# Two-layer gated convolution and grouped attention block with final normalisation

A Trainium2 kernel in raw Bass, and a series of changes to it. Each change is traced through the code, then its result is given.

Weight slabs stream through `raw` by DMA from SP. ACT rounds each half-slab into `w_hi`, Pool (DVE for the QKV stream) subtracts it to make `w_lo`, and PE multiplies the parts into PSUM. Layer A forms a gated product, convolves it with 31 taps in PSUM accumulators that ACT seeds and DVE continues, normalises, gates and projects back onto `x_sb`. Layer B transposes `x_sb`, splits it into `act_a` and `act_b`, and loops over 16 heads of attention in three groups before an output projection and a final normalisation. Many buffers share bytes with earlier ones, and counting semaphores such as `mm_done`, `hi_done`, `lo_dve`, `x1_added` and `tap_done` order the engines.

## The inputs

The reference program's inputs, by name, type and shape:

~~~text
x: float32 [1, 256, 2048]
a_norm: float32 [1, 2048]
a_w_in: float32 [1, 2048, 6144]
a_conv_w: float32 [1, 31, 2048]
a_conv_b: float32 [1, 2048]
a_ln_g: float32 [1, 2048]
a_ln_b: float32 [1, 2048]
a_w_out: float32 [1, 2048, 2048]
kv_norm: float32 [2048]
w_kv: float32 [2048, 12288]
b_norm: float32 [1, 2048]
b_w_in: float32 [1, 2048, 8192]
b_w_out: float32 [1, 2048, 2048]
rel_bias: float32 [32, 16]
final_norm: float32 [2048]
~~~

## The kernel

This version passes the check below. Parts that the changes do not touch are left out, as marked.

~~~python
import math
from contextlib import ExitStack
import concourse.bass as bass
from concourse import mybir
import numpy as np
F32 = mybir.dt.float32
F32R = mybir.dt.float32r
ALU = mybir.AluOpType
ACT = mybir.ActivationFunctionType
AX = mybir.AxisListType
P = 128
S = 256
D = 2048
KT = D // P
TT = S // P
HEADS = D // P
GROUPS = ((128, 1), (512, 4), (2048, 16))
NG = len(GROUPS)
TAPS = 31
BUCKETS = 32
MAX_DISTANCE = 2048
EPS = 1e-6
MASKED = -1e30
SCALE = float(P) ** -0.5
SLAB = 2048
HALF = SLAB // 2
CHUNK = 512
CHUNKS = D // CHUNK
RKT = 4
BIAS_W = 2 * S
TAP_ROWS = 32
ROW_CONV_B, ROW_LN_G, ROW_LN_B, ROW_A_NORM, ROW_KV_NORM, ROW_B_NORM = range(TAP_ROWS, TAP_ROWS + 6)
ROWS = TAP_ROWS + 6
def tap_row(k):
    return k if k < TAP_ROWS // 2 else k + 1
class Stream:
    def __init__(self, base, count, per_turn, ring, half_ring, lo_base):
        self.base, self.count, self.per_turn = base, count, per_turn
        self.ring, self.half_ring, self.lo_base = ring, half_ring, lo_base
    def slot(self, j):
        return RAW_SLOTS - self.ring + j % self.ring
    def half_slot(self, half):
        return HALF_SLOTS - self.half_ring + half % self.half_ring
    def slabs_before(self, turn):
        return self.base + turn * self.per_turn
    def mm_halves(self, turn, half):
        return 2 * self.base + turn * (2 * self.per_turn) + (half + 1)
    def lo_halves(self, turn, half):
        return self.lo_base + turn * (2 * self.per_turn) + (half + 1)
RAW_SLOTS, HALF_SLOTS = 5, 5
U_RING = 4
PAIR_TAPS = 28
SEEDED_FROM = 2
ACC_BANKS = (4, 5, 7)
MEAN_SLAB, SQUARE_SLOT, VAR_SLAB, STD_SLOT = 7, 10, 10, 12
SPREAD = 8
Y_LOOP_SLABS = (4, 11, 14)
PART = KT * S
AB = Stream(0, 2 * KT, 4, 4, 4, 0)
ZS = Stream(AB.base + AB.count, KT, 4, 4, 4, AB.lo_base + 2 * AB.count)
A_OUT = Stream(ZS.base + ZS.count, CHUNKS * KT // RKT, KT // RKT, 4, 4, ZS.lo_base + 2 * ZS.count)
QKV = Stream(A_OUT.base + A_OUT.count, HEADS * (3 * NG + 1), 3 * NG + 1, 5, 5, 0)
B_OUT = Stream(QKV.base + QKV.count, A_OUT.count, A_OUT.per_turn, 4, 4, A_OUT.lo_base + 2 * A_OUT.count)
def fills(stream, slot):
    n = 0
    for s in (AB, ZS, A_OUT, QKV, B_OUT):
        if s is stream:
            return n
        if slot >= RAW_SLOTS - s.ring:
            n += s.count // s.ring
def positive(eng, sem, value):
    if not isinstance(value, int) or value > 0:
        eng.wait_ge(sem, value)
def build(nc, x, a_norm, a_w_in, a_conv_w, a_conv_b, a_ln_g, a_ln_b, a_w_out, kv_norm, w_kv, b_norm,
          b_w_in, b_w_out, rel_bias, final_norm, bucket_rows, out):
    ctx = ExitStack()
    with ctx:
        def sb(name, shape, dt=F32):
            return ctx.enter_context(nc.sbuf_tensor(name, shape, dt))
        def shared(*tensors):
            with ExitStack() as early:
                return [early.enter_context(nc.sbuf_tensor(n, s, d)) for n, s, d in tensors]
        def sem(name):
            return ctx.enter_context(nc.semaphore(name))
        raw = sb("raw", [P, RAW_SLOTS, SLAB])
        w_hi = sb("w_hi", [P, HALF_SLOTS, HALF], F32R)
        w_lo = sb("w_lo", [P, HALF_SLOTS, HALF], F32R)
        ident = sb("ident", [P, P])
        mean_w = sb("mean_w", [P, P])
        param = sb("param", [P, KT, ROWS])
        stat = sb("stat", [P, 32])
        sb("gap_a", [P, 48])
        mem_a = sb("mem_a", [P, 2 * PART + 128], F32R)
        conv, gate = shared(("conv", [P, KT, S], F32), ("gate", [P, KT, S], F32))
        (param_rows,) = shared(("param_rows", [ROWS, D], F32))
        resid, gain_row = shared(("resid", [P, TT, D], F32), ("gain_row", [P, D], F32))
        mem_b = sb("mem_b", [P, 2 * PART + 128], F32R)
        sq_scrap = sb("sq_scrap", [P, CHUNK])
        r_row = sb("r_row", [P, S])
        rk_row = sb("rk_row", [P, S])
        sb("gap_y", [P, 80])
        (x_sb,) = shared(("x_sb", [P, TT, D], F32))
        y2 = sb("y2", [P, KT, S])
        (mem_y,) = shared(("mem_y", [P, 2 * PART], F32R))
        xn, u, b_sig, odd_taps, ch_sum, ln_std = shared(
            ("xn", [P, TT, D], F32), ("u", [P, U_RING, TAPS - 1 + S], F32), ("b_sig", [P, 2, S], F32),
            ("odd_taps", [P, S], F32), ("ch_sum", [P, 4, S], F32), ("ln_std", [P, S], F32))
        rows = y2[:, :, :].rearrange("p (t k) s -> p t (k s)", t=TT)
        squares = xn[:, :, :].rearrange("p t (b k s) -> p (t b) k s", b=2, s=S)
        q_t = sb("q_t", [P, NG, S])
        k_t = sb("k_t", [P, NG, S])
        v_t = sb("v_t", [P, NG, S])
        v_rows = sb("v_rows", [P, NG, TT, P])
        prob = sb("prob", [P, NG * 3 * P])
        prob_t = sb("prob_t", [P, NG, 3 * P])
        bias = sb("bias", [P, NG, S])
        z_t = sb("z_t", [P, S])
        z_tanh = sb("z_tanh", [P, S])
        z_gate = sb("z_gate", [P, S])
        diag = prob[:, 0:TT * P].rearrange("p (t k) -> p t k", t=TT)
        anti = prob[:, TT * P:2 * TT * P].rearrange("p (t k) -> p t k", t=TT)
        def act_a(kt, part):
            first = part * (PART + SPREAD) + kt * S
            return mem_a[:, first:first + S]
        def act_b(kt, part):
            first = part * (PART + SPREAD) + kt * S
            return mem_b[:, first:first + S]
        def y_in(kt, part):
            first = part * PART + kt * S
            return mem_y[:, first:first + S]
        def y2_in(kt, part):
            first = 80 + part * PART + kt * S
            return mem_a[:, first:first + S]
        bank = [ctx.enter_context(nc.psum_tensor(f"bank{i}", [P, 512], F32)) for i in range(8)]
        rel = raw[0:BUCKETS + 1, 0, NG * BIAS_W:NG * BIAS_W + HEADS]
        buckets = raw[0:BUCKETS + 1, 0, 0:NG * BIAS_W]
        bias_vec = gate[0:HEADS, 0:NG * BIAS_W // S, :].rearrange("p k s -> p (k s)")
        ln_rstd = bank[6][:, S:2 * S]
        y_stage = [bank[n][:, 0:S] for n in ACC_BANKS]
        bias_dram = nc.dram_tensor("bias_dram", [HEADS, NG * BIAS_W], F32, kind="Internal")
        resid_dram = nc.dram_tensor("resid_dram", [P, TT, D], F32, kind="Internal")
        raw_in = [sem(f"raw_in{i}") for i in range(RAW_SLOTS)]
        hi_done, lo_pool, lo_dve, mm_done = sem("hi_done"), sem("lo_pool"), sem("lo_dve"), sem("mm_done")
        x_in = [sem(f"x_in{t}") for t in range(TT)]
        rows_in, bias_in, consts, rel_mask = sem("rows_in"), sem("bias_in"), sem("consts"), sem("rel_mask")
# ... lines 146 to 154 left out
        seeded = sem("seeded")
        diag_ready, r_rows_made, r_rows_copied, v_scale_ready = (
            sem("diag_ready"), sem("r_rows_made"), sem("r_rows_copied"), sem("v_scale_ready"))
        b_gated, gate_ready = sem("b_gated"), sem("gate_ready")
        u_ready, tap_done = sem("u_ready"), sem("tap_done")
# ... lines 160 to 162 left out
        ln_scaled, swished, y_ready, y_hi, y_lo = (
            sem("ln_scaled"), sem("swished"), sem("y_ready"), sem("y_hi"), sem("y_lo"))
        x1_added, x1_squared, x1_summed, resid_stored = (
            sem("x1_added"), sem("x1_squared"), sem("x1_summed"), sem("resid_stored"))
        x1_std, x1_rstd, x1_turned = sem("x1_std"), sem("x1_rstd"), sem("x1_turned")
        kv_hi, kv_lo, qb_hi, qb_lo = sem("kv_hi"), sem("kv_lo"), sem("qb_hi"), sem("qb_lo")
# ... lines 169 to 192 left out
        def load_slab(sp, stream, turn, j, src):
            slot = stream.slot(j)
            if isinstance(turn, int) and turn == 0 and j < stream.ring:
                before = {id(AB): None, id(ZS): AB, id(A_OUT): ZS, id(QKV): A_OUT, id(B_OUT): QKV}[id(stream)]
                if before is not None:
                    last = 2 * (before.count + j - stream.ring + 1)
                    sp.wait_ge(lo_dve if before is QKV else lo_pool, before.lo_base + last)
            else:
                sp.wait_ge(lo_dve if stream is QKV else lo_pool,
                           stream.lo_halves(turn, 2 * (j - stream.ring) + 1))
            sp.dma_start(raw[:, slot, :], src).then_inc(raw_in[slot], 16)
        def split_hi(act, stream, turn, j, halves=(0, 1)):
            slot = stream.slot(j)
            loads = fills(stream, slot) + j // stream.ring + 1
            for half in (2 * j + n for n in halves):
                part = (half % 2) * HALF
                if half % 2 == 0:
                    act.wait_ge(raw_in[slot], 16 * (turn * (stream.per_turn // stream.ring) + loads))
                positive(act, mm_done, stream.mm_halves(turn, half - stream.half_ring))
                nc.scalar.activation(w_hi[:, stream.half_slot(half), :], raw[:, slot, part:part + HALF],
                                     ACT.Copy).then_inc(hi_done, 1)
        def split_lo(eng, stream, turn, j, done, halves=(0, 1)):
            slot = stream.slot(j)
            for half in (2 * j + n for n in halves):
                part = (half % 2) * HALF
                eng.wait_ge(hi_done, stream.mm_halves(turn, half))
                eng.tensor_tensor(w_lo[:, stream.half_slot(half), :], raw[:, slot, part:part + HALF],
                                  w_hi[:, stream.half_slot(half), :].bitcast(F32),
                                  ALU.subtract).then_inc(done, 1)
        def project(pe, stream, turn, j, dst, source, source_ready=None):
            for half in (2 * j, 2 * j + 1):
                project_tiles(pe, stream, turn, half, range(KT // 2), dst, source, source_ready).then_inc(mm_done, 1)
        def project_tiles(pe, stream, turn, half, tiles, dst, source, source_ready=None):
                slot = stream.half_slot(half)
                pe.wait_ge(lo_dve if stream is QKV else lo_pool, stream.lo_halves(turn, half))
                for k in tiles:
                    kt = (half % 2) * (KT // 2) + k
# ... lines 230 to 235 left out
                    mm = nc.tensor.matmul(dst[:, 0:S], wide_lo, source(kt, 0),
                                          start=False, stop=(kt == KT - 1))
                return mm
        def out_project(pe, stream, c, q, banks, source, ready):
            for half in (2 * q, 2 * q + 1):
                slot = stream.half_slot(half)
                pe.wait_ge(lo_pool, stream.lo_halves(c, half))
                for k in range(RKT // 2):
                    kt = half * (RKT // 2) + k
                    if ready is not None:
                        pe.wait_ge(ready, kt + 1)
                    wide_hi = w_hi[:, slot, k * CHUNK:(k + 1) * CHUNK]
                    wide_lo = w_lo[:, slot, k * CHUNK:(k + 1) * CHUNK]
                    for t in range(TT):
                        y_h, y_l = (source(kt, part)[:, t * P:(t + 1) * P] for part in (0, 1))
                        nc.tensor.matmul(banks[t][:, :], y_h, wide_hi, start=(kt == 0), stop=False)
                        nc.tensor.matmul(banks[t][:, :], y_h, wide_lo, start=False, stop=False)
                        mm = nc.tensor.matmul(banks[t][:, :], y_l, wide_hi, start=False, stop=(kt == KT - 1))
                mm.then_inc(mm_done, 1)
        def turned(kt):
            return bank[4 + 2 * (kt // RKT % 2) + kt % RKT // 2][:, (kt % 2) * S:(kt % 2 + 1) * S]
        def acc_of(c, k):
            return bank[ACC_BANKS[c % 3]][:, (k % 2) * S:(k % 2 + 1) * S]
        def taps_before(c):
            return sum(TAPS + 1 if n < SEEDED_FROM else TAPS - 1 for n in range(c))
        def out_project_last(pe, stream, banks, source, first_done):
            c, q = CHUNKS - 1, stream.per_turn - 1
            for t in range(TT):
                for half in (2 * q, 2 * q + 1):
                    slot = stream.half_slot(half)
                    if t == 0:
                        pe.wait_ge(lo_pool, stream.lo_halves(c, half))
                    for k in range(RKT // 2):
                        kt = half * (RKT // 2) + k
                        wide_hi = w_hi[:, slot, k * CHUNK:(k + 1) * CHUNK]
                        wide_lo = w_lo[:, slot, k * CHUNK:(k + 1) * CHUNK]
                        y_h, y_l = (source(kt, part)[:, t * P:(t + 1) * P] for part in (0, 1))
                        nc.tensor.matmul(banks[t][:, :], y_h, wide_hi, start=False, stop=False)
                        nc.tensor.matmul(banks[t][:, :], y_h, wide_lo, start=False, stop=False)
                        mm = nc.tensor.matmul(banks[t][:, :], y_l, wide_hi, start=False, stop=(kt == KT - 1))
                    if t == TT - 1:
                        mm.then_inc(mm_done, 1)
                if t == 0:
                    mm.then_inc(first_done, 1)
# ... lines 280 to 282 left out
        def out_slab(w, c, q):
            return w.rearrange("(kt p) n -> p kt n", p=P)[:, q * RKT:(q + 1) * RKT, c * CHUNK:(c + 1) * CHUNK]
        def head_slab(j, first_col):
            if j < 2 * NG:
                v, g = divmod(j, NG)
                return kv_cols[:, :, bass.ds(first_col + (2 * g + v) * D, P)]
            return q_cols[:, :, bass.ds(first_col + (j - 2 * NG) * D, P)]
        half_taps = TAP_ROWS // 2
        param_sources = ((0, a_conv_w[0, 0:half_taps, :]), (half_taps, a_conv_w[0, half_taps - 1:TAPS, :]),
# ... lines 292 to 296 left out
        def _(sp):
            x_rows = x.rearrange("b (t p) d -> p (b t) d", p=P)
            for t in range(TT):
                sp.dma_start(x_sb[:, t, :], x_rows[:, t, :]).then_inc(x_in[t], 16)
            for first, src in param_sources[:5]:
                sp.dma_start(param_rows[first:first + src.shape[0], :], src).then_inc(rows_in, 16)
            for j in range(2):
                load_slab(sp, AB, 0, j, w_in_cols[:, :, j * D:j * D + P])
# ... lines 305 to 314 left out
            sp.wait_ge(vec_copied, NG)
            sp.dma_start(bias_dram.ap(), bias_vec).then_inc(vec_stored, 16)
            with sp.Fori(1, KT // 4) as i:
                cols = [sp.snap(i * (4 * P) + 2 * D + j * P) for j in range(4)]
                for j in range(4):
                    load_slab(sp, ZS, i, j, w_in_cols[:, :, bass.ds(cols[j], P)])
            sp.wait_ge(vec_stored, 16)
            for c in range(CHUNKS):
                for q in range(A_OUT.per_turn):
                    load_slab(sp, A_OUT, c, q, out_slab(a_w_out[0], c, q))
            def load_bias(first):
                src = bass.AP(bias_dram, first, [[1, P], [BIAS_W, NG], [1, S]])
                sp.dma_start(bias[:, :, :], src).then_inc(bias_loaded, 16)
            for j in range(QKV.per_turn):
                load_slab(sp, QKV, 0, j, head_slab(j, 0))
                if j == 1:
                    sp.wait_ge(x1_added, TT * CHUNKS)
                    sp.dma_start(resid_dram.ap(), x_sb[:, :, :]).then_inc(resid_stored, 16)
            sp.wait_ge(mm_done, A_OUT.mm_halves(CHUNKS - 1, 2 * A_OUT.per_turn - 1))
            load_bias(P)
            with sp.Fori(1, HEADS) as h:
                col = sp.snap(h * P)
                cols = [sp.snap(col + (2 * (j % NG) + j // NG) * D) if j < 2 * NG
                        else sp.snap(col + (j - 2 * NG) * D) for j in range(QKV.per_turn)]
                first = sp.snap(h * (NG * BIAS_W) + P)
                for j in range(QKV.per_turn):
                    w = kv_cols if j < 2 * NG else q_cols
                    load_slab(sp, QKV, h, j, w[:, :, bass.ds(cols[j], P)])
                sp.wait_ge(bias_added, 3 * h)
                load_bias(first)
            for c in range(CHUNKS):
                for q in range(B_OUT.per_turn):
                    load_slab(sp, B_OUT, c, q, out_slab(b_w_out[0], c, q))
                    if (c, q) == (0, 1):
                        sp.wait_ge(mm_done, QKV.mm_halves(HEADS - 1, 2 * QKV.per_turn - 1))
                        sp.wait_ge(resid_stored, 16)
                        sp.dma_start(resid[:, :, :], resid_dram.ap()).then_inc(resid_in, 16)
                        sp.dma_start(gain_row[:, :], final_norm.rearrange("(a n) -> a n", a=1)
                                     .partition_broadcast(P)[:, 0, :]).then_inc(gain_in, 16)
            out_rows = out.rearrange("b (t p) d -> p (b t) d", p=P)
            for t in range(TT):
                for half in range(2):
                    cols = slice(half * (D // 2), (half + 1) * (D // 2))
                    if (t, half) == (1, 1):
                        sp.wait_ge(act_out_ready, 1)
# ... lines 360 to 364 left out
        def _(pool):
# ... lines 366 to 373 left out
            with pool.Fori(0, KT // 2) as i:
                for j in range(4):
                    split_lo(pool, AB, i, j, lo_pool)
            with pool.Fori(0, KT // 4) as i:
                for j in range(4):
                    split_lo(pool, ZS, i, j, lo_pool)
            with pool.Fori(0, CHUNKS) as c:
                for q in range(A_OUT.per_turn):
                    split_lo(pool, A_OUT, c, q, lo_pool)
            with pool.Fori(0, CHUNKS) as c:
                for q in range(B_OUT.per_turn):
                    split_lo(pool, B_OUT, c, q, lo_pool)
        @block.scalar
        def _(act):
            for first, src in param_sources[5:]:
                act.dma_start(param_rows[first:first + src.shape[0], :], src).then_inc(rows_in, 16)
            act.wait_ge(eps_set, 2)
            nc.scalar.activation(scrap, eps, ACT.Sqrt).then_inc(table_set, 1)
            for t in range(TT):
                act.wait_ge(x_in[t], 16)
                nc.scalar.activation(xn[:, t, :], x_sb[:, t, :], ACT.Square,
                                     accum_out=sq_sum[:, t:t + 1]).then_inc(x_squared, 1)
                act.wait_ge(x_squared, t + 1)
# ... lines 397 to 399 left out
            nc.scalar.activation(scrap, eps, ACT.Sigmoid).then_inc(table_set, 1)
            split_hi(act, AB, 0, 0)
            act.wait_ge(param_ready, 2)
            for kt in range(KT):
# ... lines 404 to 406 left out
                if kt in (9, 13):
                    split_hi(act, AB, 0, 1, halves=((kt - 9) // 4,))
            def gate_b(turn, n):
                act.wait_ge(mm_done, AB.mm_halves(turn, 4 * n + 3))
                positive(act, u_ready, 2 * turn + n - 1)
                nc.scalar.activation(b_sig[:, n, :], bank[2 * n + 1][:, 0:S], ACT.Sigmoid).then_inc(b_gated, 1)
            def gate_z(c):
                if c == 0:
                    act.wait_ge(vec_stored, 16)
                act.wait_ge(mm_done, ZS.mm_halves(c // 4, 2 * (c % 4) + 1))
                nc.scalar.activation(gate[:, c, :], bank[c % 4][:, 0:S], ACT.Silu).then_inc(gate_ready, 1)
            def seed_taps(c):
                act.wait_ge(u_ready, c + 1)
                positive(act, tap_done, taps_before(c - 2))
                for k in range(2):
                    acc, tap = acc_of(c, k), param[:, c, k:k + 1]
                    src = u[:, c % U_RING, k:k + S]
                    if k == 0:
                        nc.scalar.activation(acc, src, ACT.Identity, bias=param[:, c, ROW_CONV_B:ROW_CONV_B + 1],
                                             scale=tap).then_inc(seeded, 1)
                    else:
                        nc.scalar.activation(acc, src, ACT.Copy, scale=tap).then_inc(seeded, 1)
            for n in range(2, 2 * KT):
                split_hi(act, AB, n // 4, n % 4)
                if n >= 4 and n % 2 == 0:
                    c = n // 2 - 2
# ... lines 433 to 435 left out
            for n in range(KT):
                split_hi(act, ZS, n // 4, n % 4)
                if n in (0, 2):
                    gate_b(KT // 2 - 1, n // 2)
# ... lines 440 to 452 left out
            for kt in range(KT + 1):
# ... lines 454 to 463 left out
                if kt in Y_LOOP_SLABS:
                    j = Y_LOOP_SLABS.index(kt)
                    split_hi(act, A_OUT, 0, j)
                    gate_z(KT - 3 + j)
            def square_rows(c, t):
                cols = slice(c * CHUNK, (c + 1) * CHUNK)
                act.wait_ge(x1_added, TT * c + t + 1)
                positive(act, x1_squared, TT * c + t)
                nc.scalar.activation(sq_scrap[:, :], x_sb[:, t, cols], ACT.Square,
                                     accum_out=sq_part[:, t, c:c + 1]).then_inc(x1_squared, 1)
            def input_hi(c):
                act.wait_ge(x1_turned, c + 1)
                for kt in range(RKT * c, RKT * (c + 1)):
                    nc.scalar.activation(act_a(kt, 0)[:, ::-1], turned(kt), ACT.Copy,
                                         scale=param[:, kt, ROW_KV_NORM:ROW_KV_NORM + 1]).then_inc(kv_hi, 1)
                for kt in range(RKT * c, RKT * (c + 1)):
                    act.wait_ge(kv_lo, 2 * (kt // 2 + 1))
                    nc.scalar.activation(act_b(kt, 0), turned(kt), ACT.Copy,
                                         scale=param[:, kt, ROW_B_NORM:ROW_B_NORM + 1]).then_inc(qb_hi, 1)
            for n in range(3, A_OUT.count):
                c, q = divmod(n, A_OUT.per_turn)
                split_hi(act, A_OUT, c, q)
                if n == 3:
                    act.wait_ge(table_set, 2)
                    nc.scalar.activation(scrap, eps, ACT.Sqrt).then_inc(table_set, 1)
                if q == 2 and c > 0:
                    for t in range(TT):
                        square_rows(c - 1, t)
                if q == 3 and c > 0:
                    input_hi(c - 1)
            split_hi(act, QKV, 0, 0)
            split_hi(act, QKV, 0, 1, halves=(0,))
            for t in range(TT):
                square_rows(CHUNKS - 1, t)
            input_hi(CHUNKS - 1)
            for t in range(TT):
                act.wait_ge(x1_summed, t + 1)
                nc.scalar.activation(std[:, t:t + 1], sq_sum[:, t:t + 1], ACT.Sqrt, bias=eps,
                                     scale=1.0 / D).then_inc(x1_std, 1)
            split_hi(act, QKV, 0, 1, halves=(1,))
            act.wait_ge(v_scale_ready, 1)
            def copy_head(h, j):
                dst = [None, v_t, q_t][j // NG][:, j % NG, :]
                act.wait_ge(mm_done, QKV.mm_halves(h, 2 * j + 1))
                nc.scalar.activation(dst, bank[j % 2][:, 0:S], ACT.Copy).then_inc(vq_copied, 1)
            def tanh_gate(h):
                act.wait_ge(kz_copied, (h + 1) * (NG + 1))
                nc.scalar.activation(z_tanh[:, :], z_t[:, :], ACT.Tanh, scale=0.5).then_inc(z_tanh_ready, 1)
            def copy_v(h):
                act.wait_ge(v_turned, h + 1)
                for b, (g0, n) in enumerate(((0, 2), (2, 1))):
                    turned_v = bank[5 + b][:, 0:n * S].rearrange("p (g t d) -> p g t d", g=n, t=TT)
                    for t in range(TT):
                        nc.scalar.activation(v_rows[:, g0:g0 + n, t, :], turned_v[:, :, t, :], ACT.Copy,
                                             scale=v_scale[:, t:t + 1]).then_inc(v_copied, 1)
            def exps(h):
                act.wait_ge(max_ready, h + 1)
                nc.scalar.activation(prob[:, 0:NG * P], prob[:, 0:NG * P], ACT.Exp, bias=neg_max[:, 0:1],
                                     accum_out=den[:, 0:1]).then_inc(exp_done, 1)
                nc.scalar.activation(prob[:, NG * P:], prob[:, NG * P:], ACT.Exp, bias=neg_max[:, 1:2],
                                     accum_out=den[:, 1:2]).then_inc(exp_done, 1)
            def copy_probs(h):
                act.wait_ge(prob_turned, h + 1)
                for g in range(NG):
                    nc.scalar.activation(prob_t[:, g, :], bank[2 + g][:, 0:3 * P], ACT.Copy).then_inc(prob_copied, 1)
            for j in range(2, QKV.per_turn):
                split_hi(act, QKV, 0, j)
                if NG <= j - 2 < 3 * NG:
                    copy_head(0, j - 2)
                if j == 5:
                    act.wait_ge(table_set, 3)
                    nc.scalar.activation(scrap, eps, ACT.Exp).then_inc(table_set, 1)
            with act.Fori(1, HEADS) as h:
                for j in range(QKV.per_turn):
                    split_hi(act, QKV, h, j)
                    if j == 0:
                        copy_head(h - 1, QKV.per_turn - 2)
                    if NG <= j - 2 < 3 * NG:
                        copy_head(h, j - 2)
                    if j == 2:
                        copy_v(h - 1)
                        tanh_gate(h - 1)
                    if j == 3:
                        exps(h - 1)
                    if j == 6:
                        copy_probs(h - 1)
            last = HEADS - 1
            split_hi(act, B_OUT, 0, 0)
            copy_head(last, QKV.per_turn - 2)
            split_hi(act, B_OUT, 0, 1)
            act.wait_ge(y2_ready, last)
            for kt in range(last):
# ... lines 556 to 558 left out
            exps(last)
            split_hi(act, B_OUT, 0, 2)
            copy_probs(last)
            split_hi(act, B_OUT, 0, 3)
            act.wait_ge(y2_ready, HEADS)
            nc.scalar.activation(y2_in(last, 0), y2[:, last, :], ACT.Copy).then_inc(y2_hi, 1)
            def square_out(c, t):
                act.wait_ge(x2_added, TT * c + t + 1)
                if c > 0:
                    act.wait_ge(x2_squared, TT * (c - 1) + t + 1)
                nc.scalar.activation(bank[4 + t][:, :], resid[:, t, c * CHUNK:(c + 1) * CHUNK], ACT.Square,
                                     accum_out=sq_part[:, t, c:c + 1]).then_inc(x2_squared, 1)
            for n in range(B_OUT.per_turn, B_OUT.count):
                c, q = divmod(n, B_OUT.per_turn)
                split_hi(act, B_OUT, c, q)
                if n == B_OUT.per_turn:
                    act.wait_ge(table_set, 4)
# ... lines 576 to 589 left out
        def _(dve):
# ... lines 591 to 593 left out
            def scale_rows(t, std_sem, rstd_sem, normed_sem):
                dve.wait_ge(std_sem, t + 1)
                nc.vector.reciprocal(rstd[:, t:t + 1], std[:, t:t + 1]).then_inc(rstd_sem, 1)
                dve.wait_ge(rstd_sem, t + 1)
                for cols in (slice(0, D // 2), slice(D // 2, D)):
                    nc.vector.tensor_scalar(xn[:, t, cols], x_sb[:, t, cols], rstd[:, t:t + 1], None,
                                            ALU.mult).then_inc(normed_sem, 1)
            scale_rows(0, std_ready, rstd_ready, x_normed)
# ... lines 602 to 641 left out
            def taps_up_to(end):
                for n in range(done_taps[0], end):
                    c, k = n // TAPS, n % TAPS
                    tap(c, k)
                    if k == TAPS - 1 and c % 4 == 3:
                        q = c // 4
                        dve.wait_ge(tap_done, taps_before(c + 1))
                        nc.vector.tensor_reduce(ch_sum[:, q, :], conv[:, 4 * q:4 * q + 4, :].rearrange("p k s -> p s k"),
                                                AX.X, ALU.add).then_inc(ch_summed, 1)
                done_taps[0] = end
            def glu(c):
                dve.wait_ge(b_gated, c + 1)
                if c >= U_RING:
                    dve.wait_ge(tap_done, taps_before(c - U_RING + 1))
                nc.vector.tensor_tensor(u[:, c % U_RING, TAPS - 1:], bank[2 * (c % 2)][:, 0:S], b_sig[:, c % 2, :],
                                        ALU.mult).then_inc(u_ready, 1)
# ... lines 658 to 692 left out
            def wait_chunk(stream, c, t, first_done):
                if c == CHUNKS - 1 and t == 0:
                    dve.wait_ge(first_done, 1)
                else:
                    dve.wait_ge(mm_done, stream.mm_halves(c, 2 * stream.per_turn - 1))
            def sum_squares(t, squared_sem, summed_sem):
                dve.wait_ge(squared_sem, TT * (CHUNKS - 1) + t + 1)
                nc.vector.tensor_reduce(sq_sum[:, t:t + 1], sq_part[:, t, :], AX.X, ALU.add).then_inc(summed_sem, 1)
            def add_layer0(c, t):
                wait_chunk(A_OUT, c, t, a_first_done)
                cols = x_sb[:, t, c * CHUNK:(c + 1) * CHUNK]
                nc.vector.tensor_tensor(cols, bank[2 * (c % 2) + t][:, :], cols, ALU.add).then_inc(x1_added, 1)
            def input_lo(c):
                for kt in range(RKT * c, RKT * (c + 1)):
                    dve.wait_ge(kv_hi, 2 * (kt // 2 + 1))
                    nc.vector.scalar_tensor_tensor(
                        out=act_a(kt, 1)[:, ::-1], in0=turned(kt), scalar=param[:, kt, ROW_KV_NORM:ROW_KV_NORM + 1],
                        in1=act_a(kt, 0)[:, ::-1].bitcast(F32), op0=ALU.mult, op1=ALU.subtract).then_inc(kv_lo, 1)
                for kt in range(RKT * c, RKT * (c + 1)):
                    dve.wait_ge(qb_hi, 2 * (kt // 2 + 1))
                    nc.vector.scalar_tensor_tensor(
                        out=act_b(kt, 1), in0=turned(kt), scalar=param[:, kt, ROW_B_NORM:ROW_B_NORM + 1],
                        in1=act_b(kt, 0).bitcast(F32), op0=ALU.mult, op1=ALU.subtract).then_inc(qb_lo, 1)
            for c in range(CHUNKS - 1):
                for t in range(TT):
                    add_layer0(c, t)
                if c > 0:
                    input_lo(c - 1)
            input_lo(CHUNKS - 2)
            split_lo(dve, QKV, 0, 0, lo_dve)
            split_lo(dve, QKV, 0, 1, lo_dve, halves=(0,))
            for t in range(TT):
                add_layer0(CHUNKS - 1, t)
            for t in range(TT):
                sum_squares(t, x1_squared, x1_summed)
            input_lo(CHUNKS - 1)
            for t in range(TT):
                dve.wait_ge(x1_std, t + 1)
                nc.vector.reciprocal(rstd[:, t:t + 1], std[:, t:t + 1]).then_inc(x1_rstd, 1)
            dve.wait_ge(x1_rstd, TT)
            for t in range(TT):
                nc.vector.tensor_scalar(diag[:, t, :], ident[:, :], rstd[:, t:t + 1], None,
                                        ALU.mult).then_inc(diag_ready, 1)
                nc.vector.tensor_scalar(anti[:, t, ::-1], ident[:, :], rstd[:, t:t + 1], None,
                                        ALU.mult).then_inc(diag_ready, 1)
            nc.vector.tensor_scalar(q_scale, rstd, SCALE, None, ALU.mult).then_inc(r_rows_copied, 1)
            split_lo(dve, QKV, 0, 1, lo_dve, halves=(1,))
            dve.wait_ge(r_rows_made, 1)
            nc.vector.tensor_scalar(r_row[:, :], bank[2][:, 0:S], float(D), None, ALU.mult).then_inc(r_rows_copied, 1)
            nc.vector.tensor_scalar(rk_row[:, ::-1], bank[2][:, 0:S], float(D), None,
                                    ALU.mult).then_inc(r_rows_copied, 1)
            dve.wait_ge(r_rows_made, 2)
            nc.vector.tensor_scalar(v_scale, bank[3][:, 0:TT], float(D), None, ALU.mult).then_inc(v_scale_ready, 1)
            dve.wait_ge(r_rows_copied, 3)
            def scale_head(h, j):
                dst, row = (k_t[:, j, :], rk_row) if j < NG else (z_t[:, :], r_row)
                dve.wait_ge(mm_done, QKV.mm_halves(h, 2 * j + 1))
                if j == 3 * NG:
                    dve.wait_ge(z_gate_ready, h + 1)
                nc.vector.tensor_tensor(dst, bank[j % 2][:, 0:S], row[:, :], ALU.mult).then_inc(kz_copied, 1)
# ... lines 753 to 771 left out
            def normalise(h):
                dve.wait_ge(exp_done, 2 * (h + 1))
                nc.vector.reciprocal(rden, den).then_inc(rden_ready, 1)
                dve.wait_ge(rden_ready, h + 1)
                for t, cols in enumerate((prob[:, 0:NG * P], prob[:, NG * P:])):
                    nc.vector.tensor_scalar(cols, cols, rden[:, t:t + 1], None, ALU.mult).then_inc(prob_ready, 1)
            def gated(h, dst):
                dve.wait_ge(z_tanh_ready, h + 1)
                nc.vector.scalar_tensor_tensor(out=z_gate[:, :], in0=z_tanh[:, :], scalar=1.0, in1=z_t[:, :],
                                               op0=ALU.add, op1=ALU.mult).then_inc(z_gate_ready, 1)
                dve.wait_ge(z_gate_ready, h + 2)
                dve.wait_ge(attended, h + 1)
                nc.vector.scalar_tensor_tensor(out=dst, in0=bank[7][:, 0:S], scalar=0.5, in1=z_gate[:, :],
                                               op0=ALU.mult, op1=ALU.mult).then_inc(y2_ready, 1)
            for j in range(2, QKV.per_turn):
                split_lo(dve, QKV, 0, j, lo_dve)
                if j - 2 < NG:
                    scale_head(0, j - 2)
            with dve.Fori(1, HEADS) as h:
                head_before = dve.snap(h - 1)
                for j in range(QKV.per_turn):
                    split_lo(dve, QKV, h, j, lo_dve)
                    if j == 1:
                        scale_head(h - 1, QKV.per_turn - 1)
# ... lines 796 to 803 left out
                    if j == 9:
                        dve.wait_ge(resid_stored, 16)
                        gated(h - 1, y2[:, bass.ds(head_before, 1), :].rearrange("p a s -> p (a s)"))
            last = HEADS - 1
# ... lines 808 to 818 left out
            def add_layer1(c, t):
                wait_chunk(B_OUT, c, t, b_first_done)
                cols = resid[:, t, c * CHUNK:(c + 1) * CHUNK]
                nc.vector.tensor_tensor(cols, bank[2 * (c % 2) + t][:, :], cols, ALU.add).then_inc(x2_added, 1)
            def gain_columns(c, t):
                cols = slice(c * CHUNK, (c + 1) * CHUNK)
                dve.wait_ge(x2_added, TT * c + t + 1)
                nc.vector.tensor_tensor(rows[:, t, cols], resid[:, t, cols], gain_row[:, cols],
                                        ALU.mult).then_inc(gained, 1)
            def rstd_out(t):
                dve.wait_ge(x2_std, t + 1)
                nc.vector.reciprocal(rstd[:, t:t + 1], std[:, t:t + 1]).then_inc(x2_rstd, 1)
                dve.wait_ge(x2_rstd, t + 1)
            def scale_out(t, half):
                cols = slice(half * (D // 2), (half + 1) * (D // 2))
                nc.vector.tensor_scalar(rows[:, t, cols], rows[:, t, cols], rstd[:, t:t + 1], None,
                                        ALU.mult).then_inc(out_ready, 1)
# ... lines 836 to 857 left out
        def _(pe):
# ... lines 859 to 866 left out
            def turn_rows(t, normed, turned):
                for kt in range(KT):
                    if kt % (KT // 2) == 0:
                        pe.wait_ge(normed, 2 * t + kt // (KT // 2) + 1)
                    nc.tensor.transpose(bank[kt // 2][:, (kt % 2) * S + t * P:(kt % 2) * S + (t + 1) * P],
                                        xn[:, t, kt * P:(kt + 1) * P], ident[:, :]).then_inc(turned, 1)
# ... lines 873 to 910 left out
            def turn_x1(c):
                pe.wait_ge(x1_added, TT * (c + 1))
                positive(pe, qb_lo, RKT * (c - 1))
                for kt in range(RKT * c, RKT * (c + 1)):
                    for t in range(TT):
                        mm = nc.tensor.transpose(turned(kt)[:, t * P:(t + 1) * P], x_sb[:, t, kt * P:(kt + 1) * P],
                                                 ident[:, :])
                mm.then_inc(x1_turned, 1)
            for c in range(CHUNKS):
                if c < 2:
                    pe.wait_ge(gate_ready, KT - 2 + 2 * c)
                else:
                    pe.wait_ge(x1_added, TT * (c - 1))
                for q in range(A_OUT.per_turn - (c == CHUNKS - 1)):
                    out_project(pe, A_OUT, c, q, bank[2 * (c % 2):2 * (c % 2) + 2], y_in,
# ... lines 926 to 945 left out
            def scores(h):
                pe.wait_ge(kz_copied, h * (NG + 1) + NG)
                pe.wait_ge(vq_copied, (h + 1) * (2 * NG))
                for g in range(NG):
                    nc.tensor.matmul(bank[2][:, g * P:(g + 1) * P], q_t[:, g, 0:P], k_t[:, g, P:2 * P],
                                     start=True, stop=True)
                for g in range(NG):
                    dst = bank[3][:, g * S:(g + 1) * S] if g < 2 else bank[4][:, 0:S]
                    mm = nc.tensor.matmul(dst, q_t[:, g, P:2 * P], k_t[:, g, :], start=True, stop=True)
                mm.then_inc(scores_done, 1)
            def turn_v(h):
                for g in range(NG):
                    for t in range(TT):
                        at = (g % 2) * S + t * P
                        mm = nc.tensor.transpose(bank[5 + g // 2][:, at:at + P], v_t[:, g, t * P:(t + 1) * P],
                                                 ident[:, :])
                mm.then_inc(v_turned, 1)
            def turn_probs(h):
                pe.wait_ge(prob_ready, 2 * (h + 1))
                for g in range(NG):
                    late = NG * P + g * S
                    for n, col in enumerate((g * P, late + P, late)):
                        mm = nc.tensor.transpose(bank[2 + g][:, n * P:(n + 1) * P], prob[:, col:col + P], ident[:, :])
                mm.then_inc(prob_turned, 1)
            def attend(h):
                pe.wait_ge(prob_copied, NG * (h + 1))
                pe.wait_ge(v_copied, 4 * (h + 1))
                for g in range(NG):
                    nc.tensor.matmul(bank[7][:, 0:S], v_rows[:, g, 1, :], prob_t[:, g, 0:S], start=(g == 0), stop=False)
                for g in range(NG):
                    mm = nc.tensor.matmul(bank[7][:, P:S], v_rows[:, g, 0, :], prob_t[:, g, S:S + P],
                                          start=False, stop=(g == NG - 1))
                mm.then_inc(attended, 1)
# ... lines 979 to 1018 left out
INPUTS = ["x", "a_norm", "a_w_in", "a_conv_w", "a_conv_b", "a_ln_g", "a_ln_b", "a_w_out", "kv_norm", "w_kv",
# ... lines 1020 to 1034 left out
def kernel(**inputs):
# ... lines 1036 to 1040 left out
    args = [nc.dram_tensor(f"{n}_dram", a.shape, mybir.dt.from_np(a.dtype), kind="ExternalInput").ap()
            for n, a in arrays.items()]
    out = nc.dram_tensor("out_dram", (1, S, D), F32, kind="ExternalOutput").ap()
# ... lines 1044 to 1047 left out
~~~

## The check

Each version is built for the chip and then run in the instruction-level simulator with its race detector on. The run must end, and the outputs must be finite and agree with the reference within bounds. A version can fail by a data race (a PSUM bank conflict among them), a semaphore race, a deadlock, NaN or inf, wrong values, a read of memory that it has not written, or a refusal by the build. The simulator fills memory that was never written with NaN and refuses most reads of bytes that still belong to an earlier tile.

## Change 1, to the kernel above

~~~diff
--- before.py
+++ after.py
@@ -47,13 +47,14 @@
         return 2 * self.base + turn * (2 * self.per_turn) + (half + 1)
     def lo_halves(self, turn, half):
         return self.lo_base + turn * (2 * self.per_turn) + (half + 1)
-RAW_SLOTS, HALF_SLOTS = 5, 5
+RAW_SLOTS, HALF_SLOTS = 5, 6
 U_RING = 4
 PAIR_TAPS = 28
 SEEDED_FROM = 2
 ACC_BANKS = (4, 5, 7)
 MEAN_SLAB, SQUARE_SLOT, VAR_SLAB, STD_SLOT = 7, 10, 10, 12
 SPREAD = 8
+TILE = 2 * (S + SPREAD)
 Y_LOOP_SLABS = (4, 11, 14)
 PART = KT * S
 AB = Stream(0, 2 * KT, 4, 4, 4, 0)
@@ -83,22 +84,18 @@
         def sem(name):
             return ctx.enter_context(nc.semaphore(name))
         raw = sb("raw", [P, RAW_SLOTS, SLAB])
+        sq_scrap, r_row, rk_row = shared(("sq_scrap", [P, CHUNK], F32), ("r_row", [P, S], F32), ("rk_row", [P, S], F32))
         w_hi = sb("w_hi", [P, HALF_SLOTS, HALF], F32R)
         w_lo = sb("w_lo", [P, HALF_SLOTS, HALF], F32R)
         ident = sb("ident", [P, P])
         mean_w = sb("mean_w", [P, P])
         param = sb("param", [P, KT, ROWS])
         stat = sb("stat", [P, 32])
-        sb("gap_a", [P, 48])
-        mem_a = sb("mem_a", [P, 2 * PART + 128], F32R)
+        mem_a = sb("mem_a", [P, KT * TILE], F32R)
         conv, gate = shared(("conv", [P, KT, S], F32), ("gate", [P, KT, S], F32))
         (param_rows,) = shared(("param_rows", [ROWS, D], F32))
         resid, gain_row = shared(("resid", [P, TT, D], F32), ("gain_row", [P, D], F32))
-        mem_b = sb("mem_b", [P, 2 * PART + 128], F32R)
-        sq_scrap = sb("sq_scrap", [P, CHUNK])
-        r_row = sb("r_row", [P, S])
-        rk_row = sb("rk_row", [P, S])
-        sb("gap_y", [P, 80])
+        mem_b = sb("mem_b", [P, KT * TILE], F32R)
         (x_sb,) = shared(("x_sb", [P, TT, D], F32))
         y2 = sb("y2", [P, KT, S])
         (mem_y,) = shared(("mem_y", [P, 2 * PART], F32R))
@@ -120,16 +117,16 @@
         diag = prob[:, 0:TT * P].rearrange("p (t k) -> p t k", t=TT)
         anti = prob[:, TT * P:2 * TT * P].rearrange("p (t k) -> p t k", t=TT)
         def act_a(kt, part):
-            first = part * (PART + SPREAD) + kt * S
+            first = kt * TILE + part * (S + SPREAD)
             return mem_a[:, first:first + S]
         def act_b(kt, part):
-            first = part * (PART + SPREAD) + kt * S
+            first = kt * TILE + part * (S + SPREAD)
             return mem_b[:, first:first + S]
         def y_in(kt, part):
             first = part * PART + kt * S
             return mem_y[:, first:first + S]
         def y2_in(kt, part):
-            first = 80 + part * PART + kt * S
+            first = part * PART + kt * S
             return mem_a[:, first:first + S]
         bank = [ctx.enter_context(nc.psum_tensor(f"bank{i}", [P, 512], F32)) for i in range(8)]
         rel = raw[0:BUCKETS + 1, 0, NG * BIAS_W:NG * BIAS_W + HEADS]
@@ -327,11 +324,10 @@
                 sp.dma_start(bias[:, :, :], src).then_inc(bias_loaded, 16)
             for j in range(QKV.per_turn):
                 load_slab(sp, QKV, 0, j, head_slab(j, 0))
-                if j == 1:
-                    sp.wait_ge(x1_added, TT * CHUNKS)
-                    sp.dma_start(resid_dram.ap(), x_sb[:, :, :]).then_inc(resid_stored, 16)
             sp.wait_ge(mm_done, A_OUT.mm_halves(CHUNKS - 1, 2 * A_OUT.per_turn - 1))
             load_bias(P)
+            sp.wait_ge(x1_added, TT * CHUNKS)
+            sp.dma_start(resid_dram.ap(), x_sb[:, :, :]).then_inc(resid_stored, 16)
             with sp.Fori(1, HEADS) as h:
                 col = sp.snap(h * P)
                 cols = [sp.snap(col + (2 * (j % NG) + j // NG) * D) if j < 2 * NG
@@ -493,6 +489,7 @@
                     input_hi(c - 1)
             split_hi(act, QKV, 0, 0)
             split_hi(act, QKV, 0, 1, halves=(0,))
+            split_hi(act, QKV, 0, 1, halves=(1,))
             for t in range(TT):
                 square_rows(CHUNKS - 1, t)
             input_hi(CHUNKS - 1)
@@ -500,8 +497,6 @@
                 act.wait_ge(x1_summed, t + 1)
                 nc.scalar.activation(std[:, t:t + 1], sq_sum[:, t:t + 1], ACT.Sqrt, bias=eps,
                                      scale=1.0 / D).then_inc(x1_std, 1)
-            split_hi(act, QKV, 0, 1, halves=(1,))
-            act.wait_ge(v_scale_ready, 1)
             def copy_head(h, j):
                 dst = [None, v_t, q_t][j // NG][:, j % NG, :]
                 act.wait_ge(mm_done, QKV.mm_halves(h, 2 * j + 1))
@@ -716,13 +711,12 @@
             for c in range(CHUNKS - 1):
                 for t in range(TT):
                     add_layer0(c, t)
-                if c > 0:
-                    input_lo(c - 1)
-            input_lo(CHUNKS - 2)
+                input_lo(c)
             split_lo(dve, QKV, 0, 0, lo_dve)
             split_lo(dve, QKV, 0, 1, lo_dve, halves=(0,))
             for t in range(TT):
                 add_layer0(CHUNKS - 1, t)
+            split_lo(dve, QKV, 0, 1, lo_dve, halves=(1,))
             for t in range(TT):
                 sum_squares(t, x1_squared, x1_summed)
             input_lo(CHUNKS - 1)
@@ -736,7 +730,6 @@
                 nc.vector.tensor_scalar(anti[:, t, ::-1], ident[:, :], rstd[:, t:t + 1], None,
                                         ALU.mult).then_inc(diag_ready, 1)
             nc.vector.tensor_scalar(q_scale, rstd, SCALE, None, ALU.mult).then_inc(r_rows_copied, 1)
-            split_lo(dve, QKV, 0, 1, lo_dve, halves=(1,))
             dve.wait_ge(r_rows_made, 1)
             nc.vector.tensor_scalar(r_row[:, :], bank[2][:, 0:S], float(D), None, ALU.mult).then_inc(r_rows_copied, 1)
             nc.vector.tensor_scalar(rk_row[:, ::-1], bank[2][:, 0:S], float(D), None,
~~~

The change interleaves `act_a` and `act_b` parts, shares `sq_scrap`, `r_row` and `rk_row` with `w_hi`, raises `HALF_SLOTS`, moves the `resid_dram` store, `input_lo` and a QKV split, and drops ACT's `v_scale_ready` wait. Two things are to be checked: whether no `half_slot` reaches the bytes of `r_row` and `rk_row`, and whether `copy_v` is still ordered after the write of `v_scale`.

`shared` closes its stack before returning, so `w_hi` is laid over `sq_scrap`, `r_row` and `rk_row`. These take 512 + 256 + 256 = 1024 elements, exactly one `HALF`, which is slot 0. `half_slot` returns `HALF_SLOTS - self.half_ring + half % self.half_ring`. With 6 slots, a ring of 4 gives slots 2 to 5 and QKV's ring of 5 gives 1 to 5. No stream touches slot 0, so the rows survive all 16 heads.

DVE writes `v_scale` before its loop `for j in range(2, QKV.per_turn)`. ACT runs `copy_head(0, 3)` before its `Fori`, where `copy_v` first stands, and that copy waits for `mm_done` 128 + 8 = 136. PE's `project_tiles` holds half 7 until `lo_dve` is 8, the second half of `split_lo(dve, QKV, 0, j, lo_dve)` at j = 3. Three other split instructions lie between it and the `v_scale` write. The increment that makes `lo_dve` 8 sits on a compute instruction behind the `v_scale` write in DVE's in-order queue and fires on completion, so the `v_scale` write has landed before `lo_dve` is 8. `copy_v` reads the finished `v_scale`.

Verdict: it passes the check.

Result: the version passed the check.

## Change 2, to the kernel above

~~~diff
--- before.py
+++ after.py
@@ -53,9 +53,11 @@
 SEEDED_FROM = 2
 ACC_BANKS = (4, 5, 7)
 MEAN_SLAB, SQUARE_SLOT, VAR_SLAB, STD_SLOT = 7, 10, 10, 12
-SPREAD = 8
+GAPS_A = (0, 1, 6, 3, 3, 0, 5, 4, 1, 6, 1, 6, 0, 2, 6, 0, 1, 3, 5, 4, 1, 2, 2, 5, 5, 7, 5, 3, 2, 3, 3, 6)
+GAPS_B = (5, 4, 1, 5, 1, 4, 5, 7, 4, 1, 4, 4, 4, 0, 2, 7, 1, 3, 0, 0, 0, 7, 3, 7, 5, 1, 3, 2, 1, 1, 5, 3)
 Y_LOOP_SLABS = (4, 11, 14)
 PART = KT * S
+Y2_FIRST = 0
 AB = Stream(0, 2 * KT, 4, 4, 4, 0)
 ZS = Stream(AB.base + AB.count, KT, 4, 4, 4, AB.lo_base + 2 * AB.count)
 A_OUT = Stream(ZS.base + ZS.count, CHUNKS * KT // RKT, KT // RKT, 4, 4, ZS.lo_base + 2 * ZS.count)
@@ -89,16 +91,15 @@
         mean_w = sb("mean_w", [P, P])
         param = sb("param", [P, KT, ROWS])
         stat = sb("stat", [P, 32])
-        sb("gap_a", [P, 48])
-        mem_a = sb("mem_a", [P, 2 * PART + 128], F32R)
+        mem_a = sb("mem_a", [P, 2 * PART + 8 * sum(GAPS_A)], F32R)
         conv, gate = shared(("conv", [P, KT, S], F32), ("gate", [P, KT, S], F32))
         (param_rows,) = shared(("param_rows", [ROWS, D], F32))
         resid, gain_row = shared(("resid", [P, TT, D], F32), ("gain_row", [P, D], F32))
-        mem_b = sb("mem_b", [P, 2 * PART + 128], F32R)
+        mem_b = sb("mem_b", [P, 2 * PART + 8 * sum(GAPS_B)], F32R)
         sq_scrap = sb("sq_scrap", [P, CHUNK])
         r_row = sb("r_row", [P, S])
         rk_row = sb("rk_row", [P, S])
-        sb("gap_y", [P, 80])
+        sb("gap_y", [P, (128 - 8 * sum(GAPS_A + GAPS_B)) % 128])
         (x_sb,) = shared(("x_sb", [P, TT, D], F32))
         y2 = sb("y2", [P, KT, S])
         (mem_y,) = shared(("mem_y", [P, 2 * PART], F32R))
@@ -119,17 +120,19 @@
         z_gate = sb("z_gate", [P, S])
         diag = prob[:, 0:TT * P].rearrange("p (t k) -> p t k", t=TT)
         anti = prob[:, TT * P:2 * TT * P].rearrange("p (t k) -> p t k", t=TT)
+        def place(gaps, kt, part):
+            n = 2 * kt + part
+            first = n * S + 8 * sum(gaps[:n + 1])
+            return slice(first, first + S)
         def act_a(kt, part):
-            first = part * (PART + SPREAD) + kt * S
-            return mem_a[:, first:first + S]
+            return mem_a[:, place(GAPS_A, kt, part)]
         def act_b(kt, part):
-            first = part * (PART + SPREAD) + kt * S
-            return mem_b[:, first:first + S]
+            return mem_b[:, place(GAPS_B, kt, part)]
         def y_in(kt, part):
             first = part * PART + kt * S
             return mem_y[:, first:first + S]
         def y2_in(kt, part):
-            first = 80 + part * PART + kt * S
+            first = Y2_FIRST + part * PART + kt * S
             return mem_a[:, first:first + S]
         bank = [ctx.enter_context(nc.psum_tensor(f"bank{i}", [P, 512], F32)) for i in range(8)]
         rel = raw[0:BUCKETS + 1, 0, NG * BIAS_W:NG * BIAS_W + HEADS]
@@ -716,9 +719,7 @@
             for c in range(CHUNKS - 1):
                 for t in range(TT):
                     add_layer0(c, t)
-                if c > 0:
-                    input_lo(c - 1)
-            input_lo(CHUNKS - 2)
+                input_lo(c)
             split_lo(dve, QKV, 0, 0, lo_dve)
             split_lo(dve, QKV, 0, 1, lo_dve, halves=(0,))
             for t in range(TT):
~~~

The change places `act_a` and `act_b` tiles through per-tile gap tables, starts `y2_in` at offset 0, resizes the buffers and calls `input_lo(c)` directly after `add_layer0` of the same chunk. Two things are to be checked: whether `place` yields disjoint slices inside `mem_a` and `mem_b`, and whether `kv_hi` and `qb_hi` can reach the counts `input_lo(c)` awaits before DVE runs the next chunk's `add_layer0`.

`place` starts tile n = 2 * kt + part at `n * S + 8 * sum(gaps[:n + 1])`, so tile n + 1 begins 256 + 8 * gaps[n + 1] elements later and no gap is negative. The tables sum to 101 and 100. Tile 31 ends at 7936 + 808 + 256 = 9000 in `mem_a` and at 8992 in `mem_b`, exactly their widths. The printed buffers up to the end of `mem_y` take 210,944 bytes per partition, within the 208 KiB that the Trainium skill, page "SBUF — State Buffer", gives as usable. The slices are disjoint and fit.

`input_lo(c)` needs `input_hi(c)`, which ACT reaches after `split_hi(act, A_OUT, c, q)` for slab 3 of chunk c + 1 and `square_rows(c, t)`. The split needs PE's halves 2 and 3 of chunk c + 1, which starts on `gate_ready` or on `x1_added` 2c. `turn_x1(c)` and `square_rows` need at most `x1_added` 2c + 2, already counted. ACT's four `kv_hi` copies wait for nothing from DVE, and its `qb_hi` copies need only the `kv_lo` that DVE has just raised. No count comes from chunk c + 1's `add_layer0`.

Verdict: it passes the check.

Result: the version passed the check.

## Change 3, on top of change 2

~~~diff
--- before.py
+++ after.py
@@ -330,11 +330,10 @@
                 sp.dma_start(bias[:, :, :], src).then_inc(bias_loaded, 16)
             for j in range(QKV.per_turn):
                 load_slab(sp, QKV, 0, j, head_slab(j, 0))
-                if j == 1:
-                    sp.wait_ge(x1_added, TT * CHUNKS)
-                    sp.dma_start(resid_dram.ap(), x_sb[:, :, :]).then_inc(resid_stored, 16)
             sp.wait_ge(mm_done, A_OUT.mm_halves(CHUNKS - 1, 2 * A_OUT.per_turn - 1))
             load_bias(P)
+            sp.wait_ge(x1_added, TT * CHUNKS)
+            sp.dma_start(resid_dram.ap(), x_sb[:, :, :]).then_inc(resid_stored, 16)
             with sp.Fori(1, HEADS) as h:
                 col = sp.snap(h * P)
                 cols = [sp.snap(col + (2 * (j % NG) + j // NG) * D) if j < 2 * NG
~~~

The change moves the store of `x_sb` to `resid_dram`, with its `x1_added` wait, from after the second QKV slab load to after `load_bias(P)`. Two things are to be checked: whether every write to `y2`, which shares bytes with `x_sb`, waits for `resid_stored`, and whether the SP queue can reach the store without a wait that itself depends on `resid_stored`.

`x_sb` is taken through `shared` directly before `y2`, and both hold 4096 elements per partition, so they are the same bytes. The printed write through `gated` stands at `if j == 9:` inside `with dve.Fori(1, HEADS) as h:`, directly behind `dve.wait_ge(resid_stored, 16)`. DVE cannot pass its first trip without the full 16, so every later DVE write to those bytes, including `gain_columns` through `rows`, lies behind it too. The store itself waits for `x1_added` 8, all of `add_layer0`.

SP now reaches the store after ten slab loads, an `mm_done` wait of 128 and `load_bias(P)`. Loads 5 to 9 wait for `lo_dve` 2, 4, 6, 8 and 10, which DVE raises with slabs 0 to 4 of head 0. The DVE work up to there, `input_lo`, the scale rows and `scale_head(0, j - 2)`, never waits for `resid_stored`. That wait comes one head later, at slab 9 of head 1, whose loads stand behind the store on SP. The store is issued before anything needs it, and no circle forms.

Verdict: it passes the check.

Result: the version passed the check.

## Change 4, on top of change 1

~~~diff
--- before.py
+++ after.py
@@ -324,10 +324,11 @@
                 sp.dma_start(bias[:, :, :], src).then_inc(bias_loaded, 16)
             for j in range(QKV.per_turn):
                 load_slab(sp, QKV, 0, j, head_slab(j, 0))
+                if j == 1:
+                    sp.wait_ge(x1_added, TT * CHUNKS)
+                    sp.dma_start(resid_dram.ap(), x_sb[:, :, :]).then_inc(resid_stored, 16)
             sp.wait_ge(mm_done, A_OUT.mm_halves(CHUNKS - 1, 2 * A_OUT.per_turn - 1))
             load_bias(P)
-            sp.wait_ge(x1_added, TT * CHUNKS)
-            sp.dma_start(resid_dram.ap(), x_sb[:, :, :]).then_inc(resid_stored, 16)
             with sp.Fori(1, HEADS) as h:
                 col = sp.snap(h * P)
                 cols = [sp.snap(col + (2 * (j % NG) + j // NG) * D) if j < 2 * NG
@@ -528,6 +529,7 @@
                 if j == 5:
                     act.wait_ge(table_set, 3)
                     nc.scalar.activation(scrap, eps, ACT.Exp).then_inc(table_set, 1)
+            act.wait_ge(v_scale_ready, 1)
             with act.Fori(1, HEADS) as h:
                 for j in range(QKV.per_turn):
                     split_hi(act, QKV, h, j)
~~~

The change returns the `resid_dram` store to its place after the second QKV slab load and adds an ACT wait on `v_scale_ready` before the head loop. Two things are to be checked: whether `x1_added` can reach `TT * CHUNKS` with only two QKV slabs loaded, and whether the new `v_scale_ready` wait precedes every `copy_v` without holding up work DVE needs to signal it.

`x1_added` rises by one for each `add_layer0`, 2 row tiles times 4 chunks, so `TT * CHUNKS` is 8. Before its last two additions DVE runs `split_lo` on both halves of QKV slab 0 and the first half of slab 1. Their `hi_done` comes from ACT's splits of the same two slabs, which SP loaded at j = 0 and j = 1. The additions then wait for `a_first_done` and for `mm_done` 128, the end of A_OUT, whose slabs were all queued on SP earlier. Nothing in the chain uses QKV slab 2, so SP's wait ends.

Every printed `copy_v` call lies inside `with act.Fori(1, HEADS) as h:`, and the new wait stands directly in front of it. DVE needs from ACT both halves of slab 1, `square_rows`, `input_hi(CHUNKS - 1)` and the two `ACT.Sqrt` results before it writes `v_scale`; ACT queues all of these ahead of the wait. ACT's `copy_head(0, 7)` has by then needed `mm_done` 144, hence `lo_dve` 16, which DVE raises after writing `v_scale`. The wait holds up nothing DVE needs.

Verdict: it passes the check.

Result: the version passed the check.

## Change 5, on top of change 4

~~~diff
--- before.py
+++ after.py
@@ -47,7 +47,7 @@
         return 2 * self.base + turn * (2 * self.per_turn) + (half + 1)
     def lo_halves(self, turn, half):
         return self.lo_base + turn * (2 * self.per_turn) + (half + 1)
-RAW_SLOTS, HALF_SLOTS = 5, 6
+RAW_SLOTS, HALF_SLOTS = 5, 5
 U_RING = 4
 PAIR_TAPS = 28
 SEEDED_FROM = 2
@@ -490,7 +490,6 @@
                     input_hi(c - 1)
             split_hi(act, QKV, 0, 0)
             split_hi(act, QKV, 0, 1, halves=(0,))
-            split_hi(act, QKV, 0, 1, halves=(1,))
             for t in range(TT):
                 square_rows(CHUNKS - 1, t)
             input_hi(CHUNKS - 1)
@@ -498,6 +497,8 @@
                 act.wait_ge(x1_summed, t + 1)
                 nc.scalar.activation(std[:, t:t + 1], sq_sum[:, t:t + 1], ACT.Sqrt, bias=eps,
                                      scale=1.0 / D).then_inc(x1_std, 1)
+            split_hi(act, QKV, 0, 1, halves=(1,))
+            act.wait_ge(v_scale_ready, 1)
             def copy_head(h, j):
                 dst = [None, v_t, q_t][j // NG][:, j % NG, :]
                 act.wait_ge(mm_done, QKV.mm_halves(h, 2 * j + 1))
@@ -529,7 +530,6 @@
                 if j == 5:
                     act.wait_ge(table_set, 3)
                     nc.scalar.activation(scrap, eps, ACT.Exp).then_inc(table_set, 1)
-            act.wait_ge(v_scale_ready, 1)
             with act.Fori(1, HEADS) as h:
                 for j in range(QKV.per_turn):
                     split_hi(act, QKV, h, j)
@@ -718,7 +718,6 @@
             split_lo(dve, QKV, 0, 1, lo_dve, halves=(0,))
             for t in range(TT):
                 add_layer0(CHUNKS - 1, t)
-            split_lo(dve, QKV, 0, 1, lo_dve, halves=(1,))
             for t in range(TT):
                 sum_squares(t, x1_squared, x1_summed)
             input_lo(CHUNKS - 1)
@@ -732,6 +731,7 @@
                 nc.vector.tensor_scalar(anti[:, t, ::-1], ident[:, :], rstd[:, t:t + 1], None,
                                         ALU.mult).then_inc(diag_ready, 1)
             nc.vector.tensor_scalar(q_scale, rstd, SCALE, None, ALU.mult).then_inc(r_rows_copied, 1)
+            split_lo(dve, QKV, 0, 1, lo_dve, halves=(1,))
             dve.wait_ge(r_rows_made, 1)
             nc.vector.tensor_scalar(r_row[:, :], bank[2][:, 0:S], float(D), None, ALU.mult).then_inc(r_rows_copied, 1)
             nc.vector.tensor_scalar(rk_row[:, ::-1], bank[2][:, 0:S], float(D), None,
~~~

The change sets `HALF_SLOTS` back to 5, moves the second half-split of QKV slab 1 later on ACT and DVE, and puts ACT's `v_scale_ready` wait before the first heads' copies. Two things are to be checked: whether the `w_hi` slots that QKV uses stay clear of `sq_scrap`, `r_row` and `rk_row`, and whether DVE can signal `v_scale_ready` without ACT work queued behind that wait.

`sq_scrap`, `r_row` and `rk_row` take 512 + 256 + 256 = 1024 elements at the start of `w_hi`, exactly slot 0. With `HALF_SLOTS` 5, QKV's `half_slot` gives 5 - 5 + half % 5, so half 0 is slot 0. ACT's `split_hi(act, QKV, 0, 0)` puts weights there, and PE reads them for its first QKV product once `lo_dve` is 1. ACT then runs `square_rows(CHUNKS - 1, t)`, whose Square writes `sq_scrap`, the first 512 elements of that slot. Its waits are `x1_added` 7 and `x1_squared` 6. The addition behind `x1_added` 7 waits for `a_first_done`, an A_OUT count that PE raises ahead of half 0's own `mm_done` 129, so neither covers PE's read of QKV half 0.

The `v_scale_ready` wait is sound: ACT issues slab 1's second half, the squares, `input_hi` and both `ACT.Sqrt` ahead of it.

A second fault is that half 5 also lands in slot 0 and overwrites `r_row` and `rk_row`, which `scale_head` still reads. It comes later on ACT's queue. The squares race with the weight read first, and PE can multiply by squared residuals.

Verdict: it fails with a data race.

Result: the version failed with a data race.

~~~text
RaceCondition: Single-core race (core 0)
WRITE(sq_scrap) without proper synchronization with prior op READ(w_hi) which is PE instruction #2772, but this WRITE is only synchronized with PE instructions through #2759.
Prior Instruction I-4931 :  PE Matmult wait:S[lo_dve]>=1 out=[dt.float32@bank0_set:[[512, 128], [1, 256]]] in=[dt.float32r@mem_a_set:[[8448, 128], [1, 256]], dt.float32r@w_hi_set:[[5120, 128], [1, 128]]] start_tensor_calc=True stop_tensor_calc=False tile_size=(128, 128) tile_position=(0, 0) 
Current Instruction I-1169 : ACT Activation wait:S[x1_squared]>=6 out=[dt.float32@sq_scrap_set:[[512, 128], [1, 512]], dt.float32@stat_set+9:[[32, 128], [1, 1]]] in=[dt.float32@x_sb_set+1536:[[4096, 128], [1, 512]], 0, 1, 0] func=ActivationFunctionType.Square  update:S[x1_squared]++1
~~~
